# A change to a kernel

A Trainium2 kernel in raw Bass. Each change is traced through the code before it is run; then its result is given, and at the end why.

## The inputs

From the reference program:

~~~python
D_MODEL = 1024
BATCH = 1
SEQ = 512
DEPTH = 1
GRID_W = 64
CTX_LEN = 256
D_MIX = D_MODEL
GLA_WIDTH = D_MIX // 2
GLA_HEADS = 4
GLA_DV = GLA_WIDTH // GLA_HEADS
GLA_DK = GLA_DV // 2
GLA_QK = GLA_HEADS * GLA_DK
GLA_LOWRANK = 16
GLA_TAU = 16.0
GLA_CHUNK = 64
SC_WIDTH = D_MIX - GLA_WIDTH
D_FF = 2816
EPS = 1e-6
COL_K = 0
COL_V = COL_K + GLA_QK
COL_AF = COL_V + GLA_WIDTH
COL_AB = COL_AF + GLA_LOWRANK
COL_Q = COL_AB + GLA_LOWRANK
COL_OG = COL_Q + GLA_QK
COL_SB = COL_OG + GLA_WIDTH
COL_SC = COL_SB + SC_WIDTH
COL_SX = COL_SC + SC_WIDTH
D_IN = COL_SX + SC_WIDTH
POOL_WINDOWS = (2, 4, 8, 16)
N_POOL_GROUPS = len(POOL_WINDOWS)
POOL_WIDTH = D_MODEL
POOL_GROUP = POOL_WIDTH // N_POOL_GROUPS
HEAD_DIM = 64
N_Q_HEADS = D_MODEL // HEAD_DIM
N_KV_HEADS = 2
GQA_GROUP = N_Q_HEADS // N_KV_HEADS
WINDOW = 128
BLOCK = 128
ROPE_DIM = HEAD_DIM // 4
ROPE_THETA = 500000.0
Q_WIDTH = N_Q_HEADS * HEAD_DIM
KV_WIDTH = N_KV_HEADS * HEAD_DIM
CONV_WIDTH = 3
def setup_inputs(seed=0):
    out = dict(first_inputs(seed))
    for name, value in second_inputs(seed + 1).items():
        if name != "x":
            out[name + "_2"] = value
    return out
def setup_inputs(seed=0):
    import zlib
    import numpy as np
    out = dict(_drawn_inputs(seed))
    spreads = {}
    factors = {'b_af': 3.888,
     'b_ab': 5.084,
     'g_head': 3.786,
     'b_sc': 8.0,
     'b_cf': 8.0,
     'attn_norm_2': 2.886,
     'b_gate_2': 3.86,
     'q_norm_2': 8.0,
     'k_norm_2': 8.0,
     'sinks_2': 52.571,
     'conv_b_2': 5.133,
     'ffn_norm_2': 3.351}
    for name, (base, spread) in spreads.items():
        noise = np.random.default_rng([zlib.crc32(name.encode()), seed]).standard_normal(out[name].shape)
        drawn = base * np.exp(spread * noise) if base else spread * noise
        out[name] = jnp.asarray(drawn.astype(out[name].dtype))
    for name, factor in factors.items():
        out[name] = (out[name] * factor).astype(out[name].dtype)
    return out
~~~

## The kernel

This version passes the check below. Parts that the changes do not touch are left out, as marked.

~~~python
import concourse.bass as bass
from concourse import mybir
from contextlib import ExitStack
import numpy as np
F32 = mybir.dt.float32
F32R = mybir.dt.float32r
I32 = mybir.dt.int32
ALU = mybir.AluOpType
ACT = mybir.ActivationFunctionType
AX = mybir.AxisListType
P = 128
D = 1024
T = 512
TC = 256
KT = D // P
EPS = 1e-6
GH, DK, DV = 4, 64, 128
TAU = 16.0
CHUNKS = T // P
ALL_CHUNKS = (T + TC) // P
FF = 2816
FT = FF // P
GRID = 64
ROWS = T // GRID
QH, HD = 16, 64
KV = 2
NQK = QH + KV
HALF_ROPE = 8
BLOCKS = T // P
# ... lines 30 to 52 left out
LEVELS = [64, 32, 16, 8, 4, 2, 1]
# ... lines 54 to 90 left out
class Order:
# ... lines 92 to 96 left out
    def wait(self):
# ... lines 98 to 103 left out
def build_program(nc, a, out):
    ctx = ExitStack()
    scope = [ctx]
    def sb(name, shape, dt=F32):
        return scope[-1].enter_context(nc.sbuf_tensor(name, shape, dt))
    held = [0]
    def region(kb, *groups):
        made = {}
        for group in groups:
            with ExitStack() as g:
                used = 0
                for name, shape, dt in group:
                    made[name] = g.enter_context(nc.sbuf_tensor(name, shape, dt))
                    used += int(np.prod(shape[1:])) * (1 if dt == mybir.dt.uint8 else 4)
                assert used <= kb * 1024, (group[0][0], used / 1024)
        held[0] += 1
        sb(f"region_{held[0]}", [P, kb * 256])
        return made
    xT = sb("xT", [P, KT, T])
# ... lines 123 to 128 left out
    cond = sb("cond", [P, KT, 2])
    mod = sb("mod", [P, 48, 2])
    scale_in = sb("scale_in", [P, 3, KT])
# ... lines 132 to 137 stand in the diff
    sinks = sb("sinks", [P, QH])
    positions = sb("positions", [P, BLOCKS], I32)
# ... lines 140 to 147 stand in the diff
                ("ada_acc_1", [P, 512], F32)],
               [("kd", [P, BLOCKS, 2 * P], F32), ("v2", [P, BLOCKS, P], F32), ("pt_sb", [P, 2, 512], F32),
                ("o_tok", [P, 2, 512], F32)])
    M = {}
    with ExitStack() as mix1:
# ... lines 153 to 164 left out
        M |= region(6, [("par_rows", [P, PAR_TILES, P], F32)], [("al", [33, T + TC], F32), ("gw", [33, 512], F32)],
                    [("c_sc", [P, T], F32), ("c_p", [P, T], F32), ("c_acc", [P, T], F32)])
        scope.pop()
# ... lines 168 to 181 stand in the diff
        scope.pop()
    sb("region_mixers_and_ffn", [P, 96 * 256])
    norm_sq, norm_acc, norm_root, norm_rinv, norm_t, g_e, g_z, g_att, g_qe, ada_acc_1, kd, v2, pt_sb, o_tok = N.values()
    hc_hi, hc_lo, ys_hi, ys_lo, p1, p2, yg_hi, yg_lo = (M[k] for k in (
        "hc_hi", "hc_lo", "ys_hi", "ys_lo", "p1", "p2", "yg_hi", "yg_lo"))
    x_tok, v_tok, B, mo, G, og, SS, ctxT, k_ctx, s_tmp, oT, ada = (M[k] for k in (
        "x_tok", "v_tok", "B", "mo", "G", "og", "SS", "ctxT", "k_ctx", "s_tmp", "oT", "ada"))
# ... lines 189 to 197 stand in the diff
    def column(name, i=0, n=1):
        return par[:, bass.ds(PAR[name] + i, n)]
# ... lines 200 to 209 left out
    def S(name):
        if name not in sems:
            sems[name] = ctx.enter_context(nc.semaphore(name))
        return sems[name]
# ... lines 214 to 227 left out
    EARLY = 6
# ... lines 229 to 245 left out
    FIRST, at = {}, 0
    for name, n, _, _ in PHASES:
        FIRST[name] = at
        at += n
    UNITS = at
# ... lines 251 to 261 left out
    def load_par_rows(engine, half):
        engine.wait_ge(S("rows_cleared"), 1)
        for name, first, n, src in PAR_LOADS[half::2]:
# ... lines 265 to 279 stand in the diff
        return FIRST["pool"] + p if p < 4 else FIRST["pool_late"] + p - 4
    def gate_parts(s):
        return [(EARLY + i // 3, i % 3) for i in (2 * s, 2 * s + 1) if i < 3 * (16 - EARLY)]
# ... lines 283 to 298 stand in the diff
    @block.sync
    def _(sp):
        def load_unit(u, slot, source):
            src, n = source
# ... lines 303 to 347 left out
        for n, (k0, k1, t0, t1) in enumerate(OUT_GROUPS):
            sp.wait_ge(S("result_copied"), n + 1)
            cols = slice(k0 * P, k1 * P)
# ... lines 351 to 354 left out
    def _(pool):
        HEAD_COLUMNS = 16
        def split(u, slot, loads):
# ... lines 358 to 365 left out
            pool.tensor_tensor(w_lo[:, slot % 2, :], raw[:, slot, :], w_hi[:, slot % 2, :].bitcast(F32),
                               ALU.subtract).then_inc(S("lo_split"), 1)
        pool.wait_ge(S("consts_loaded"), 16)
        def stream(first, end):
            turns = (end - first) // 4
            with pool.Fori(0, turns) as turn:
                for u in range(first, first + 4):
# ... lines 373 to 399 stand in the diff
            nc.tensor.matmul(dst, lhs_hi, rhs_hi, start=first, stop=False)
            nc.tensor.matmul(dst, lhs_hi, rhs_lo, start=False, stop=False)
            return nc.tensor.matmul(dst, lhs_lo, rhs_hi, start=False, stop=last)
        def wait_unit(u):
            pe.wait_ge(S("lo_split"), u + 1)
        def channels(dst, slot, hi, lo, tiles=range(KT), first=0, last=KT - 1):
# ... lines 406 to 433 left out
        def ada_sum(chunk):
# ... lines 435 to 437 left out
            for i in range(4):
                mm = nc.tensor.matmul(ps[:, 1, 4 * chunk + i:4 * chunk + i + 1], ada_acc[chunk % 2][:, i * P:(i + 1) * P],
# ... lines 440 to 449 stand in the diff
            for t in range(n // P):
                mm = nc.tensor.matmul(ps[:, stat_bank(k), t * P:(t + 1) * P], token_rinv[:, k, t:t + 1].broadcast_to([P, P]),
                                      const("ident", P), start=True, stop=True)
            mm.then_inc(S(done), 1)
        def sum_tiles(k, bank_free):
            pe.wait_ge(*bank_free)
            for m in range(KT):
                pe.wait_ge(S("norm_squared"), KT * k + m + 1)
                nc.tensor.matmul(ps[:, 7, :], const("mean").broadcast_to([P, P]), norm_sq[:, m % 2, :], start=(m == 0), stop=(m == KT - 1))\
                    .then_inc(S("norm_ss" if m == KT - 1 else "square_used"), 1)
        pe.wait_ge(S("consts_loaded"), 16)
        for n in range(14):
# ... lines 462 to 469 left out
            for r in range(4):
                if n < 8:
                    src = x_tok[:, r, n * P:(n + 1) * P]
                elif n < 10:
                    if r == 3:
                        continue
                    src = par_rows[:, 3 * (n - 8) + r, :]
                else:
                    k = 2 * (n - 10) + r // 2
                    src = x_tok[:, CHUNKS + r % 2, k * P:(k + 1) * P]
                mm = nc.tensor.transpose(ps[:, n % 6, r * P:(r + 1) * P], src, const("ident", P))
# ... lines 481 to 687 left out
        sum_tiles(3, (S("rinv_ready"), 3))
        def ffn(i, up, down, modulation, between):
# ... lines 690 to 711 left out
            for m in range(KT):
                for i, (k0, n) in enumerate(DOWN_PIECES):
# ... lines 714 to 721 left out
                    mm.then_inc(S("units_done"), 1)
                    between(m, i)
                if m == 0:
                    pe.wait_ge(S("taps_done"), base + FT)
                    pe.wait_ge(S("gated"), base + FT)
# ... lines 727 to 735 stand in the diff
                for kk in range(n_k):
                    k = n_k * i + kk
                    if first_wait:
                        pe.wait_ge(*h_done(3, k))
# ... lines 740 to 749 stand in the diff
            if part == 0:
                wait_unit(u)
# ... lines 752 to 758 stand in the diff
        for p in range(8):
            u = pool_unit(p)
            wait_unit(u)
            pe.wait_ge(S("qkv_copied"), 5 + p if p < 4 else 8)
            if p >= 4:
                pe.wait_ge(S("pool_copied"), p - 3)
            channels(ps[:, 4 + p % 4, :], u % 2, h_hi, h_lo).then_inc(S("units_done"), 1)
            if p == 3:
                for s in range(2):
                    for part in range(3):
                        gate_part(s, part)
        for s in range(1, EARLY):
            for part in range(3) if s > 1 else ():
                gate_part(s, part)
# ... lines 773 to 779 stand in the diff
                    pe.wait_ge(S("kd_ready"), 1)
                for r in range(4):
                    src = qkv[:, n // 2, (4 * (n % 2) + r) * P:(4 * (n % 2) + r + 1) * P] if n < 8 else \
                        kd[:, r, (n - 8) * P:(n - 7) * P]
                    mm = nc.tensor.transpose(ps[:, 2 + n % 2, r * P:(r + 1) * P], src, const("ident", P))
                mm.then_inc(S("q_turned"), 1)
        pe.wait_ge(S("pool_copied"), 8)
        for i in range(2):
            u = FIRST["wpool"] + i
            wait_unit(u)
            for n in range(4):
# ... lines 791 to 801 left out
        def scores(s):
# ... lines 803 to 808 left out
            for i in range(4):
                h = 4 * g + i
                rows = slice((h % 2) * HD, (h % 2) * HD + HD)
                dst = ps[:, 2 + i % 2, (i // 2) * 256 + (0 if n else P):(i // 2) * 256 + 256]
# ... lines 813 to 854 left out
        for s in range(STEPS):
# ... lines 856 to 863 left out
            if len(parts) > 1:
# ... lines 865 to 871 stand in the diff
            wait_unit(u)
# ... lines 873 to 876 left out
            mm.then_inc(S("units_done"), 1)
# ... lines 878 to 883 left out
                mm = nc.tensor.transpose(ps[:, OUT_BANKS[n], r * P:(r + 1) * P], xT[:, k, t * P:(t + 1) * P], const("ident", P))
# ... lines 885 to 895 left out
    def _(act):
        order = Order(act, S("scalar_order"))
        def activate(*args, **kw):
            return nc.scalar.activation(*args, **kw)
        act.dma_start(cst[:, :], a["consts"]).then_inc(S("consts_loaded"), 16)
        load_par_rows(act, 0)
        def square(k, m, src, wait, n=T):
            wait(m)
            dst = norm_sq[:, m % 2, 0:n]
            if k in TILED:
# ... lines 906 to 912 stand in the diff
                if k >= 1:
# ... lines 914 to 920 stand in the diff
        def root(k, n=T):
            act.wait_ge(S("norm_ss"), k + 1)
            if k in TILED:
                activate(norm_root[:, :], ps[:, 7, :], ACT.Sqrt, bias=const("eps")).then_inc(S("norm_rooted"), 1)
                return
            activate(token_root[:, k, 0:n // P], ps[:, stat_bank(k), 0:n // P], ACT.Sqrt, bias=const("eps")).then_inc(S("norm_rooted"), 1)
        def shifted(i, m, dst, shift, n=T):
# ... lines 928 to 964 left out
        def copy_k(j):
            act.wait_ge(S("units_done"), FIRST["k"] + j + 1)
            bank = 2 - 2 * j
# ... lines 968 to 1025 left out
        def query_decay(c):
# ... lines 1027 to 1030 left out
            activate(g_qe[:, :].rearrange("p (h t) -> p h t", h=GH), B[:, :, c * P:(c + 1) * P], ACT.Exp,
                     scale=1.0 / TAU).then_inc(S("qe_decay"), 1)
# ... lines 1033 to 1084 left out
        head_square(CHUNKS - 1)
        head_roots(CHUNKS - 1)
# ... lines 1087 to 1102 stand in the diff
            root(k)
            for m in range(KT):
                shifted(i, m, h_hi, shift)
        modulate(3, 2, lambda m: mod[:, 24 + m, 0:1], 0)
        def ffn_pair(i, up, j, s, n):
            if i == 0:
                act.wait_ge(S("units_done"), j * 2 + (FIRST[up] + 1))
# ... lines 1110 to 1112 left out
            activate(f_acc[:, s, :], ps[:, 2 * s, :] if i == 0 else norm_t[:, s, :], ACT.Identity,
                     scale=column("w_cf_a", j + 4 * FT) if i == 0 else column("conv_w_2_b", j),
                     bias=column("b_cf" if i == 0 else "conv_b_2", j)).then_inc(S("centered"), 1)
            if i == 1:
                act.wait_ge(S("f_ready"), n + 1)
                act.wait_ge(S("up_scaled"), j * 2 + 2)
                activate(f_act[:, s, :], norm_sq[:, s, :], ACT.Identity, scale=column("conv_w_2_b", j + FT),
                         bias=column("conv_b_2", j + FT)).then_inc(S("centered_val"), 1)
# ... lines 1121 to 1123 left out
            activate((f_act if i == 0 else f_acc)[:, s, :], f_acc[:, s, :], ACT.Silu).then_inc(S("silu_done"), 1)
            act.wait_ge(S("gated"), n + 1)
            activate(f_hi[:, bass.ds(j, 1), :].rearrange("p a t -> p (a t)"), f_act[:, s, :], ACT.Copy).then_inc(S("f_hi_ready"), 1)
        def ffn(i, up):
            with act.Fori(0, FT // 2) as turn:
                activate(small[:, 84 + i:85 + i], const("one"), ACT.Silu).then_inc(S("silu_loaded"), 1)
# ... lines 1130 to 1171 stand in the diff
                activate(qT[:, 4 * (n % 2):4 * (n % 2) + 4, (n // 2) * P:(n // 2 + 1) * P],
                         ps[:, 2 + n % 2, :].rearrange("p (k t) -> p k t", k=4), ACT.Copy).then_inc(S("qT_copied"), 1)
            else:
                activate(kT[:, n - 8, :], ps[:, 2 + n % 2, :], ACT.Copy).then_inc(S("qT_copied"), 1)
        def turned_and_gates(i):
            turned(2 * i)
            turned(2 * i + 1)
            for s in (0, 1) if i == 0 else (i + 1,):
# ... lines 1180 to 1187 stand in the diff
        turned_and_gates(4)
        STEPS = 4 * BLOCKS
        def stat(s, i):
            n = (s // 4) % 2
# ... lines 1192 to 1224 left out
        for k in range(KT):
            if k % 4 == 0:
                act.wait_ge(S("y2_sum"), k // 4 + 1)
            activate(y2_hi[:, k, :], qT[:, k, :], ACT.Copy).then_inc(S("y2_hi_ready"), 1)
        load_sqrt(1)
        for m in range(KT):
            act.wait_ge(*x_done(2, m))
# ... lines 1232 to 1239 stand in the diff
            used = (k1 - k0) * (t1 + 1 - t0) * P
            activate(result[:, t0:t1 + 1, k0 * P:k1 * P], ps[:, OUT_BANKS[n], 0:used].rearrange("p (t d) -> p t d", t=t1 + 1 - t0),
                     ACT.Copy).then_inc(S("result_copied"), 1)
    @block.vector
    def _(dve):
        order = Order(dve, S("vector_order"))
        vec = nc.vector
# ... lines 1247 to 1249 left out
        for n in range(14):
            dve.wait_ge(S("turned"), n + 1)
            if n < 8:
                dst, src = xT[:, n, :], ps[:, n % 6, :]
            elif n < 10:
                dst, src = par[:, 3 * (n - 8) * P:3 * (n - 7) * P], ps[:, n % 6, 0:3 * P]
            else:
                dst, src = ctxT[:, 2 * (n - 10):2 * (n - 10) + 2, :].rearrange("p k t -> p (k t)"), ps[:, n % 6, :]
            vec.tensor_copy(dst, src).then_inc(S("turned_out"), 1)
            if n == 9:
# ... lines 1260 to 1271 stand in the diff
            dve.wait_ge(S("norm_rooted"), k + 1)
            if k in TILED:
                vec.reciprocal(norm_rinv[:, :], norm_root[:, :]).then_inc(S("rinv_ready"), 1)
                return
            vec.reciprocal(token_rinv[:, k, 0:n // P], token_root[:, k, 0:n // P]).then_inc(S("norm_inverted"), 1)
# ... lines 1277 to 1289 left out
        def modulated(k, i, src, scale, shift, hi, lo, n=T):
            dve.wait_ge(S("rinv_ready"), k + 1)
            rinv = norm_rinv[:, :] if k in TILED else ps[:, stat_bank(k), 0:n]
            for m in range(KT):
                scaled(i, m, src, scale, n, rinv)
                if m >= 1:
                    low_part(i, m - 1, hi, lo, shift, n)
            low_part(i, KT - 1, hi, lo, shift, n)
# ... lines 1298 to 1483 left out
        up, down = slice(0, DK), slice(DK, P)
# ... lines 1485 to 1523 left out
        def gated_residual(k, r, gate, mo_tile, hs):
            invert(k)
            dve.wait_ge(S("rinv_ready"), k + 1)
            dve.wait_ge(*h_done(hs, KT - 2))
            dve.wait_ge(*h_done(hs, KT - 1))
            for m in range(KT + 1):
                if m < KT:
                    if m >= 2:
                        dve.wait_ge(*x_done(r, m - 2))
                    src = mo_tile if m == 0 else ps[:, m - 1, :]
                    vec.scalar_tensor_tensor(norm_t[:, m % 2, :], src, gate_out[:, gate, m:m + 1], norm_rinv[:, :],
                                             ALU.mult, ALU.mult).then_inc(S("branch_normed"), 1)
                if m % 2:
                    dve.wait_ge(S("branch_normed"), KT * r + m)
                    vec.tensor_tensor(xT[:, m - 1, :], xT[:, m - 1, :], norm_t[:, (m - 1) % 2, :], ALU.add)\
                        .then_inc(S("x_ready"), 1)
# ... lines 1540 to 1587 left out
        def ffn(i, up):
            with dve.Fori(0, FT // 2) as turn:
                order.start(turn, 2 * (7 if i == 0 else 3), FT // 2)
                for s in range(2):
# ... lines 1592 to 1602 stand in the diff
            order.done(ins)
            order.wait()
# ... lines 1605 to 1611 left out
        for part in two_pi_parts():
            link(vec.scalar_tensor_tensor(trig[:, 1, :], trig[:, 0, :], -part, trig[:, 1, :], ALU.mult, ALU.add))
        below_pi = float(np.nextafter(np.float32(np.pi), np.float32(0)))
# ... lines 1615 to 1656 stand in the diff
                order.done(vec.tensor_copy(nxt[:, 0:d], cur[:, 0:d]))
                link(vec.tensor_tensor(nxt[:, d:], cur[:, d:], cur[:, :T - d], ALU.add))
# ... lines 1659 to 1661 left out
            c0 = CONST["inv_count"] + 16 * g
            link(vec.tensor_tensor(res[:, 0:16], cur[:, 0:16], cst[:, c0:c0 + 16], ALU.mult))
# ... lines 1664 to 1669 stand in the diff
                    dve.wait_ge(S("mixed"), 3 * i + n + 1)
                else:
                    dve.wait_ge(S("units_done"), FIRST["wpool"] + i + 1)
# ... lines 1673 to 1676 left out
        def maxima(s):
            n, g = s // 4, s % 4
            keys = slice(0 if n else P, 2 * P)
            stat = att_stat[:, n % 2]
# ... lines 1681 to 1690 left out
            hs = slice(4 * g, 4 * g + 4)
# ... lines 1692 to 1695 left out
        def outputs(n):
            stat = att_stat[:, n % 2]
# ... lines 1698 to 1709 left out
        def pool_gated(k):
            dve.wait_ge(S("gate_tanh"), k + 1)
            vec.scalar_tensor_tensor(ya[:, k, :], ga[:, k, :], 1.0, ya[:, k, :], ALU.add, ALU.mult).then_inc(S("pool_gated"), 1)
        def attention_gated(k, tok):
            link(vec.scalar_tensor_tensor(qT[:, k, tok], ga[:, k, tok], 1.0, qT[:, k, tok], ALU.add, ALU.mult))
# ... lines 1715 to 1720 stand in the diff
                maxima(s + 1)
# ... lines 1722 to 1729 stand in the diff
                    dve.wait_ge(S("bT_copied"), 2 * BLOCKS - 2)
                for k in ((0, 1, 2, 3), (4, 5), (6,))[s - STEPS + 3]:
                    dve.wait_ge(S("gate_tanh"), 9 + k)
                    order.done(attention_gated(k, slice(0, T - P)))
        outputs(BLOCKS - 1)
        dve.wait_ge(S("gate_tanh"), 16)
        order.done(attention_gated(KT - 1, slice(0, T - P)))
        for half in range(2):
            dve.wait_ge(S("bT_copied"), 2 * BLOCKS - 1 + half)
            attention_gated(slice(4 * half, 4 * half + 4), slice(T - P, T)).then_inc(S("y2_sum"), 1)
        for k in range(KT):
            dve.wait_ge(S("y2_hi_ready"), k + 1)
            vec.tensor_tensor(y2_lo[:, k, :], qT[:, k, :], y2_hi[:, k, :].bitcast(F32), ALU.subtract).then_inc(S("y2_ready"), 1)
# ... lines 1743 to 1751 stand in the diff
        dve.wait_ge(S("rinv_ready"), 7)
        ffn(1, "up2")
        for m in range(KT):
            dve.wait_ge(*down_ready("down2", m))
            vec.tensor_tensor(xT[:, m, :], xT[:, m, :], ps[:, (m + 7) % 8, :], ALU.add).then_inc(S("final_ready"), 1)
# ... lines 1757 to 1763 left out
def kernel(**inputs):
# ... lines 1765 to 1774 left out
    result = run_bass_kernel_spmd(nc, [{f"in_{name}": x for name, x in arrays.items()}], core_ids=[0])
    return result.results[0]["out"].reshape(1, T, D)
~~~

## The check

Each version is built for the chip and then run in the instruction-level simulator with its race detector on. The run must end, and the outputs must be finite and agree with the reference within bounds. A version can fail by a data race, a semaphore race, a deadlock, NaN or inf, wrong values, a read of memory that it has not written, or a refusal by the build. The simulator fills memory that was never written with NaN and refuses most reads of bytes that still belong to an earlier tile.

## Change 1, to the kernel above

~~~diff
--- before.py
+++ after.py
@@ -132,6 +132,7 @@
     gate_out = sb("gate_out", [P, 2, KT])
     dec = sb("dec", [P, GH, ALL_CHUNKS])
     small = sb("small", [P, 96])
+    head_eps = sb("head_eps", [P, BLOCKS])
     token_root, token_rinv = sb("token_root", [P, 7, 4]), sb("token_rinv", [P, 7, 4])
     head_root, head_rinv = sb("head_root", [P, CHUNKS, GH]), sb("head_rinv", [P, CHUNKS, GH])
     head_norms = sb("head_norms", [P, 2, HD])
@@ -140,8 +141,9 @@
     half_gate_bias = sb("half_gate_bias", [P, 16])
     trig = sb("trig", [P, 6, BLOCKS * HALF_ROPE])
     att_stat = sb("att_stat", [P, 2, 5, QH])
-    H = region(32, [("h_hi", [P, KT, T], F32R), ("h_lo", [P, KT, T], F32R)], [("result", [P, BLOCKS, D], F32)])
-    h_hi, h_lo, result = H["h_hi"], H["h_lo"], H["result"]
+    H = region(32, [("h_hi", [P, KT, T], F32R), ("h_lo", [P, KT, T], F32R)], [("result", [P, BLOCKS, D], F32)],
+               [("mo2", [P, KT, T], F32)])
+    h_hi, h_lo, result, mo2 = H["h_hi"], H["h_lo"], H["result"], H["mo2"]
     N = region(14, [("norm_sq", [P, 2, T], F32), ("norm_acc", [P, T], F32), ("norm_root", [P, T], F32),
                     ("norm_rinv", [P, T], F32), ("norm_t", [P, 2, T], F32)],
                [("g_e", [P, 2, T], F32), ("g_z", [P, 2, T], F32), ("g_att", [P, T], F32), ("g_qe", [P, T], F32),
@@ -168,14 +170,14 @@
     with ExitStack() as ffn1:
         scope.append(ffn1)
         M |= region(88, [("f_hi", [P, FT, T], F32R), ("f_lo", [P, FT, T], F32R)])
-        M |= region(8, [("f_acc", [P, 2, T], F32), ("f_act", [P, 2, T], F32)], [("mo2", [P, T], F32)])
+        M |= region(8, [("f_acc", [P, 2, T], F32), ("f_act", [P, 2, T], F32)])
         scope.pop()
     with ExitStack() as mix2:
         scope.append(mix2)
         M |= region(32, [("pl_hi", [P, KT, T], F32R), ("pl_lo", [P, KT, T], F32R)],
                     [("y2_hi", [P, KT, T], F32R), ("y2_lo", [P, KT, T], F32R)])
         M |= region(16, [("ya", [P, KT, T], F32)])
-        M |= region(20, [("qkv", [P, BLOCKS, 1152], F32)], [("ga", [P, KT, T], F32)])
+        M |= region(20, [("qkv", [P, BLOCKS, 1152], F32), ("rinv_2", [P, T], F32)], [("ga", [P, KT, T], F32)])
         M |= region(20, [("squares2", [P, BLOCKS, NQK * HD], F32)], [("qT", [P, KT, T], F32), ("kT", [P, KV, T], F32)])
         M |= region(8, [("rot", [P, 2, BLOCKS * NQK * HALF_ROPE], F32)], [("pw", [P, 4, T], F32)],
                     [("scores_sb", [P, 8, 2 * P], F32)])
@@ -189,9 +191,9 @@
     ada_first = M["ada_first"]
     ada_acc = (M["ada_acc_0"], ada_acc_1)
     par_rows, al, gw, c_sc, c_p, c_acc = (M[k] for k in ("par_rows", "al", "gw", "c_sc", "c_p", "c_acc"))
-    f_hi, f_lo, mo2, f_acc, f_act = (M[k] for k in ("f_hi", "f_lo", "mo2", "f_acc", "f_act"))
-    pl_hi, pl_lo, y2_hi, y2_lo, ya, qkv, ga, squares2, qT, kT, pw, rot, scores_sb = (M[k] for k in (
-        "pl_hi", "pl_lo", "y2_hi", "y2_lo", "ya", "qkv", "ga", "squares2", "qT", "kT", "pw", "rot", "scores_sb"))
+    f_hi, f_lo, f_acc, f_act = (M[k] for k in ("f_hi", "f_lo", "f_acc", "f_act"))
+    pl_hi, pl_lo, y2_hi, y2_lo, ya, qkv, rinv_2, ga, squares2, qT, kT, pw, rot, scores_sb = (M[k] for k in (
+        "pl_hi", "pl_lo", "y2_hi", "y2_lo", "ya", "qkv", "rinv_2", "ga", "squares2", "qT", "kT", "pw", "rot", "scores_sb"))
     ps = ctx.enter_context(nc.psum_tensor("ps", [P, 8, 512], F32))
     def const(name, n=1, rows=P):
         return cst[0:rows, CONST[name]:CONST[name] + n]
@@ -265,15 +267,19 @@
             r = PAR[name] + first
             engine.dma_start(par_rows[r % P:r % P + n, r // P, :], src).then_inc(S("par_loaded"), 16)
     def stat_bank(k):
-        return 6 if k == 1 else 7
-    SUMMED = [0, 1, 2, 4, 6]
-    TILED = [3, 5]
+        return {1: 6, 5: 0}.get(k, 7)
+    SUMMED = [0, 1, 2, 4, 5, 6]
+    TILED = [3]
+    ADDS = {0: 7, 1: 7, 2: 6, 4: 6, 5: 7, 6: 7}
+    def added(k, n):
+        return sum(ADDS[j] for j in SUMMED if j < k) + n
     def down_ready(name, m):
         return S("units_done"), FIRST[name] + len(DOWN_PIECES) * (m + 1)
     OUT_GROUPS = [(0, 4, t, t) for t in range(BLOCKS)] + [(4, 7, t, t) for t in range(BLOCKS)] + [(7, 8, 0, BLOCKS - 1)]
     OUT_BANKS = [7, 0, 1, 2, 3, 4, 5, 7, 0]
     def out_ready(m):
         return (S("units_done"), FIRST["out_g"] + m // 2 + 1) if m % 2 else (S("out_done"), m // 2 + 1)
+    HEAD_PARTS = [slice(0, QH // 2), slice(QH // 2, QH), slice(QH, NQK)]
     def gate_unit(s):
         return FIRST["gp_first"] + s if s < 2 else FIRST["gp_early"] + s - 2 if s < EARLY else FIRST["gp"] + s - EARLY
     def pool_unit(p):
@@ -283,16 +289,15 @@
     def gate_done_in(s):
         return next((tile for tile, part in gate_parts(s) if part == 2), None)
     def x_done(r, m):
-        if r < 2:
-            return (S("x_ready_pool" if m % 2 else "x_ready"), KT // 2 * r + m // 2 + 1)
-        return S("x_ready"), KT + m + 1
+        if r == 0:
+            return S("x_ready_pool" if m % 2 else "x_ready"), m // 2 + 1
+        return S("x_ready"), KT // 2 + KT * (r - 1) + m + 1
     def h_done(i, m):
         if i < 2:
             return S("h_ready"), KT * i + m + 1
-        if i == 4:
-            return S("h_ready"), 3 * KT + m + 1
-        half = KT // 2 * (i - 2) + m // 2 + 1
-        return (S("h_ready_pool"), half) if m % 2 else (S("h_ready"), 2 * KT + half)
+        if i >= 3:
+            return S("h_ready"), 2 * KT + KT // 2 + KT * (i - 3) + m + 1
+        return (S("h_ready_pool"), m // 2 + 1) if m % 2 else (S("h_ready"), 2 * KT + m // 2 + 1)
     def normed(m):
         return (norm_t, norm_sq)[(m // 2) % 2][:, m % 2, :]
     block = ctx.enter_context(nc.Block())
@@ -373,27 +378,21 @@
                     split(turn * 4 + u, u % 4, turn * 16 + 16 * (u // 4 + 1))
             for u in range(first + 4 * turns, end):
                 split(u, u % 4, 16 * (u // 4 + 1))
-        def residual_odd(r):
+        def residual_odd():
             for m in range(1, KT, 2):
-                pool.wait_ge(S("branch_normed"), KT * r + m + 1)
+                pool.wait_ge(S("branch_normed"), m + 1)
                 pool.tensor_tensor(xT[:, m, :], xT[:, m, :], norm_t[:, 1, :], ALU.add).then_inc(S("x_ready_pool"), 1)
-        def low_odd(i):
+        def low_odd():
             for m in range(1, KT, 2):
-                if i == 2:
-                    pool.wait_ge(S("shifted"), m // 2 + 1)
-                else:
-                    pool.wait_ge(S("h_hi_ready"), KT * i + m + 1)
+                pool.wait_ge(S("shifted"), m // 2 + 1)
                 pool.tensor_tensor(h_lo[:, m, :], normed(m), h_hi[:, m, :].bitcast(F32), ALU.subtract)\
                     .then_inc(S("h_ready_pool"), 1)
         for u in range(4):
             split(u, u, 16)
         stream(4, FIRST["up"] + 2)
-        residual_odd(0)
-        low_odd(2)
-        stream(FIRST["up"] + 2, FIRST["q2a"] + 2)
-        residual_odd(1)
-        low_odd(3)
-        stream(FIRST["q2a"] + 2, UNITS)
+        residual_odd()
+        low_odd()
+        stream(FIRST["up"] + 2, UNITS)
     @block.tensor
     def _(pe):
         def triple(dst, lhs_hi, lhs_lo, rhs_hi, rhs_lo, first, last):
@@ -440,10 +439,16 @@
                                       const("ones"), start=True, stop=True)
             mm.then_inc(S("ada_out"), 1)
         def sum_squares(k, n):
-            pe.wait_ge(S("norm_added"), 7 * SUMMED.index(k) + 7)
+            pe.wait_ge(S("norm_added"), added(k, ADDS[k]))
+            whole = ADDS[k] == KT - 1
             for t in range(n // P):
                 mm = nc.tensor.matmul(ps[:, stat_bank(k), t:t + 1], norm_acc[:, t * P:(t + 1) * P], const("mean"),
-                                      start=True, stop=True)
+                                      start=(t == 0), stop=whole, skip_group_check=True)
+            if not whole:
+                pe.wait_ge(S("norm_squared"), KT * k + KT)
+                for t in range(n // P):
+                    mm = nc.tensor.matmul(ps[:, stat_bank(k), t:t + 1], norm_sq[:, (KT - 1) % 2, t * P:(t + 1) * P], const("mean"),
+                                          start=False, stop=True, skip_group_check=True)
             mm.then_inc(S("norm_ss"), 1)
         def spread(k, n, done):
             pe.wait_ge(S("norm_inverted"), SUMMED.index(k) + 1)
@@ -727,9 +732,8 @@
         ffn(0, "up", "down", 2, lambda m, i: None)
         pe.wait_ge(S("mo_copied"), 2)
         sum_squares(4, T)
-        spread(4, T, "rinv_spread")
-        sum_tiles(5, (S("rinv_ready"), 5))
-        def token_units(name, n_k, width, bank, first_wait):
+        spread(4, T, "rinv_ready")
+        def token_units(name, n_k, width, bank, first_wait, after=lambda i: None):
             for i in range(KT // n_k):
                 u = FIRST[name] + i
                 wait_unit(u)
@@ -740,10 +744,17 @@
                     for t in range(BLOCKS):
                         mm = tokens(ps[:, bank + t, 0:width], u % 2, h_hi, h_lo, k, kk, width, t, k == 0, k == KT - 1)
                 mm.then_inc(S("units_done"), 1)
+                after(i)
+        def token_stats(i):
+            if i == 0:
+                pe.wait_ge(S("qkv_copied"), 1)
+                sum_squares(5, T)
+            elif i == 1:
+                spread(5, T, "rinv_spread")
         token_units("q2a", 2, 512, 0, True)
-        pe.wait_ge(S("norm_scaled"), 4 * KT)
-        token_units("q2b", 2, 512, 4, False)
+        token_units("q2b", 2, 512, 4, False, token_stats)
         pe.wait_ge(S("qkv_copied"), 4)
+        pe.wait_ge(S("rinv_ready"), 6)
         token_units("kv2", 4, 256, 0, False)
         def gate_part(s, part):
             u = gate_unit(s)
@@ -752,7 +763,7 @@
                 if s < 2:
                     pe.wait_ge(S("qkv_copied"), 16)
                 else:
-                    pe.wait_ge(S("gate_tanh"), s - 1)
+                    pe.wait_ge(S("gate_scaled"), s - 1)
             mm = channels(ps[:, s % 2, :], u % 2, h_hi, h_lo, (range(3), range(3, 6), range(6, 8))[part])
             if part == 2:
                 mm.then_inc(S("units_done"), 1)
@@ -773,7 +784,7 @@
             for n in (2 * s - 2, 2 * s - 1):
                 if n == 0:
                     pe.wait_ge(S("qkv_copied"), 16)
-                    pe.wait_ge(S("qk_ready"), 1)
+                    pe.wait_ge(S("qk_ready"), 2)
                 elif n >= 2:
                     pe.wait_ge(S("qT_copied"), n - 1)
                 if n == 8:
@@ -865,7 +876,7 @@
                 gate_part(*parts[1])
             weigh(s)
         turn_outputs(BLOCKS - 1)
-        pe.wait_ge(S("gate_tanh"), 16)
+        pe.wait_ge(S("gate_scaled"), 16)
         pe.wait_ge(S("bT_copied"), 2 * BLOCKS)
         for m in range(KT):
             u = FIRST["out2"] + m
@@ -906,7 +917,7 @@
                 if m >= 2:
                     act.wait_ge(S("square_used"), 7 * TILED.index(k) + m - 1)
                 elif k - 1 in SUMMED:
-                    act.wait_ge(S("norm_added"), 7 * SUMMED.index(k - 1) + 7)
+                    act.wait_ge(S("norm_added"), added(k - 1, ADDS[k - 1]))
                 else:
                     act.wait_ge(S("norm_ss"), k)
             elif m == 0:
@@ -914,7 +925,7 @@
                     act.wait_ge(S("norm_ss"), k)
                 dst = norm_acc[:, 0:n]
             elif m >= 3:
-                act.wait_ge(S("norm_added"), 7 * SUMMED.index(k) + m - 2)
+                act.wait_ge(S("norm_added"), added(k, m - 2))
             activate(dst, src(m), ACT.Square).then_inc(S("norm_squared"), 1)
         def load_sqrt(i):
             activate(small[:, 82 + i:83 + i], const("one"), ACT.Sqrt).then_inc(S("sqrt_loaded"), 1)
@@ -1087,16 +1098,18 @@
         for h in range(GH):
             act.wait_ge(S("head_gated"), 2)
             activate(yg_hi[:, h, :], oT[:, h, :], ACT.Copy).then_inc(S("y_hi_ready"), 1)
-        def post_squares(k, wait, first_tile):
+        def post_squares(k, wait, kept, tiles):
             for m in range(KT):
                 square(k, m, lambda m: ps[:, (m + 7) % 8, :], wait)
-                if m == 0:
-                    activate(first_tile, ps[:, 7, :], ACT.Copy).then_inc(S("mo_copied"), 1)
+                if m < tiles:
+                    activate(kept[:, m, :], ps[:, (m + 7) % 8, :], ACT.Copy).then_inc(S("mo_copied"), 1)
             root(k)
-            act.wait_ge(S("rinv_spread"), k // 2)
-            activate(norm_rinv[:, :], ps[:, 7, :], ACT.Copy).then_inc(S("rinv_ready"), 1)
+        def copy_rinv(k, dst):
+            act.wait_ge(S("rinv_spread"), {2: 1, 5: 2, 6: 3}[k])
+            activate(dst, ps[:, stat_bank(k), :], ACT.Copy).then_inc(S("rinv_ready"), 1)
         act.wait_ge(S("y_ready"), 8)
-        post_squares(2, lambda m: act.wait_ge(*out_ready(m)), mo[:, 0, :])
+        post_squares(2, lambda m: act.wait_ge(*out_ready(m)), mo, 1)
+        copy_rinv(2, norm_rinv[:, :])
         def modulate(k, i, shift, residual):
             for m in range(KT):
                 square(k, m, lambda m: xT[:, m, :], lambda m: act.wait_ge(*x_done(residual, m)))
@@ -1130,42 +1143,51 @@
                 for s in range(2):
                     ffn_pair(i, up, turn * 2 + s, s, turn * 2 + (s + FT * i))
         ffn(0, "up")
+        act.wait_ge(S("angles_ready"), 1)
+        activate(trig[:, 4, :], trig[:, 2, :], ACT.Sin).then_inc(S("sines_ready"), 1)
+        activate(trig[:, 5, :], trig[:, 3, :], ACT.Sin, scale=-1.0, bias=const("half_pi")).then_inc(S("sines_ready"), 1)
         load_sqrt(0)
-        post_squares(4, lambda m: act.wait_ge(*down_ready("down", m)), mo2[:, :])
-        modulate(5, 3, lambda m: const("zero"), 1)
+        post_squares(4, lambda m: act.wait_ge(*down_ready("down", m)), mo2, KT)
+        for m in range(KT):
+            act.wait_ge(*x_done(1, m))
+            activate(h_hi[:, m, :], xT[:, m, :], ACT.Copy, scale=column("attn_norm_2", m)).then_inc(S("h_hi_ready"), 1)
+        for m in range(KT):
+            square(5, m, lambda m: xT[:, m, :], lambda m: act.wait_ge(*x_done(1, m)))
+        def head_squares(i):
+            cols = HEAD_PARTS[i]
+            cols = slice(cols.start * HD, cols.stop * HD)
+            for t in range(BLOCKS):
+                act.wait_ge(S("qkv_copied"), 4 * i + t + 1 if i < 2 else 2 * t + 9)
+                activate(squares2[:, t, cols], qkv[:, t, cols], ACT.Square).then_inc(S("qk_squared"), 1)
+        def head_part_roots(i):
+            act.wait_ge(S("qk_summed"), i + 1)
+            act.wait_ge(S("head_eps_ready"), 1)
+            for t in range(BLOCKS):
+                v = small[:, t * NQK + HEAD_PARTS[i].start:t * NQK + HEAD_PARTS[i].stop]
+                activate(v, v, ACT.Sqrt, bias=head_eps[:, t:t + 1], scale=1.0 / HD).then_inc(S("qk_rooted"), 1)
         for n, (name, cols) in enumerate((("q2a", slice(0, 512)), ("q2b", slice(512, 1024)))):
             act.wait_ge(S("units_done"), FIRST[name] + 4)
             for t in range(BLOCKS):
                 activate(qkv[:, t, cols], ps[:, 4 * n + t, :], ACT.Copy).then_inc(S("qkv_copied"), 1)
+            head_squares(n)
+            if n == 0:
+                root(5)
+            head_part_roots(n)
+            if n == 0:
+                copy_rinv(5, rinv_2[:, :])
         act.wait_ge(S("units_done"), FIRST["kv2"] + 2)
         for t in range(BLOCKS):
             activate(qkv[:, t, 1024:1152], ps[:, t, 0:P], ACT.Copy).then_inc(S("qkv_copied"), 1)
-            activate(v2[:, t, :], ps[:, t, P:2 * P], ACT.Copy).then_inc(S("qkv_copied"), 1)
-        act.wait_ge(S("angles_ready"), 1)
-        activate(trig[:, 4, :], trig[:, 2, :], ACT.Sin).then_inc(S("sines_ready"), 1)
-        activate(trig[:, 5, :], trig[:, 3, :], ACT.Sin, scale=-1.0, bias=const("half_pi")).then_inc(S("sines_ready"), 1)
-        act.wait_ge(S("qkv_copied"), 16)
-        for t in range(BLOCKS):
-            activate(squares2[:, t, :], qkv[:, t, :], ACT.Square).then_inc(S("qk_squared"), 1)
-        def pool_copy(p):
-            act.wait_ge(S("units_done"), pool_unit(p) + 1)
-            if p >= 2:
-                act.wait_ge(S("pooled"), p - 1)
-            activate(pw[:, p % 2, :], ps[:, 4 + p % 4, :], ACT.Copy).then_inc(S("pool_copied"), 1)
+            activate(v2[:, t, :], ps[:, t, P:2 * P], ACT.Copy, scale=token_rinv[:, 5, t:t + 1]).then_inc(S("qkv_copied"), 1)
+        head_squares(2)
+        head_part_roots(2)
         def pool_hi(p):
             act.wait_ge(S("pooled"), p + 1)
             g = p // 2
             activate(pl_hi[:, p, :], pw[:, 2 + (g + 1) % 2, :], ACT.Copy).then_inc(S("pl_hi_ready"), 1)
-        act.wait_ge(S("qk_summed"), 1)
-        activate(small[:, 0:72], small[:, 0:72], ACT.Sqrt, bias=const("eps"), scale=1.0 / HD).then_inc(S("qk_rooted"), 1)
-        act.wait_ge(S("qk_ready"), 1)
-        pool_copy(0)
-        pool_copy(1)
         def gate(s):
-            act.wait_ge(S("units_done"), gate_unit(s) + 1)
-            if s >= 8:
-                act.wait_ge(S("pool_gated"), s - 7)
-            activate(ga[:, s % 8, :], ps[:, s % 2, :], ACT.Tanh, scale=0.5, bias=half_gate_bias[:, s:s + 1]).then_inc(S("gate_tanh"), 1)
+            act.wait_ge(S("gate_scaled"), s + 1)
+            activate(ga[:, s % 8, :], ga[:, s % 8, :], ACT.Tanh, scale=0.5, bias=half_gate_bias[:, s:s + 1]).then_inc(S("gate_tanh"), 1)
         def turned(n):
             act.wait_ge(S("q_turned"), n + 1)
             if n < 8:
@@ -1180,8 +1202,6 @@
                 gate(s)
         for p in range(8):
             pool_hi(p)
-            if p + 2 < 8:
-                pool_copy(p + 2)
             if p >= 5:
                 turned_and_gates(p - 5)
         turned_and_gates(3)
@@ -1232,8 +1252,7 @@
             activate(h_hi[:, m, :], xT[:, m, :], ACT.Copy, scale=column("ffn_norm_2", m)).then_inc(S("h_hi_ready"), 1)
             square(6, m, lambda m: xT[:, m, :], lambda m: act.wait_ge(*x_done(2, m)))
         root(6)
-        act.wait_ge(S("rinv_spread"), 3)
-        activate(norm_rinv[:, :], ps[:, 7, :], ACT.Copy).then_inc(S("rinv_ready"), 1)
+        copy_rinv(6, norm_rinv[:, :])
         ffn(1, "up2")
         for n, (k0, k1, t0, t1) in enumerate(OUT_GROUPS):
             act.wait_ge(S("result_turned"), n + 1)
@@ -1260,12 +1279,12 @@
                 vec.memset(gw[:, :], 0.0).then_inc(S("gw_cleared"), 1)
                 vec.memset(al[32:33, :], 1.0).then_inc(S("gw_cleared"), 1)
         def add_squares(k, n=T):
-            for m in range(1, KT):
+            for m in range(1, ADDS[k] + 1):
                 add_square(k, m, n)
         def add_square(k, m, n):
             dve.wait_ge(S("norm_squared"), KT * k + m + 1)
             if m >= 2:
-                dve.wait_ge(S("norm_added"), 7 * SUMMED.index(k) + m - 1)
+                dve.wait_ge(S("norm_added"), added(k, m - 1))
             vec.tensor_tensor(norm_acc[:, 0:n], norm_acc[:, 0:n], norm_sq[:, m % 2, 0:n], ALU.add)\
                 .then_inc(S("norm_added"), 1)
         def invert(k, n=T):
@@ -1592,11 +1611,6 @@
                     ffn_pair(i, up, turn * 2 + s, s, turn * 2 + (s + FT * i))
                 order.end()
         ffn(0, "up")
-        add_squares(4)
-        dve.wait_ge(S("mo_copied"), 2)
-        gated_residual(4, 1, 1, mo2[:, :], 2)
-        invert(5)
-        modulated(5, 3, lambda m: xT[:, m, :], lambda m: column("attn_norm_2", m), lambda m: const("zero"), h_hi, h_lo)
         dve.wait_ge(S("heads_loaded"), 64)
         t4 = lambda i: trig[:, i, :].rearrange("p (t f) -> p t f", f=HALF_ROPE)
         def link(ins):
@@ -1615,42 +1629,76 @@
         link(vec.tensor_scalar(trig[:, 2, :], trig[:, 1, :], below_pi, -below_pi, ALU.min, ALU.max))
         link(vec.tensor_scalar(trig[:, 3, :], trig[:, 2, :], -1.0, None, ALU.mult))
         vec.tensor_tensor(trig[:, 3, :], trig[:, 3, :], trig[:, 2, :], ALU.max).then_inc(S("angles_ready"), 1)
-        link(vec.tensor_scalar(head_norms[:, 0, :], head_norms[:, 0, :], HD ** -0.5, None, ALU.mult))
+        link(vec.tensor_scalar(head_norms[:, 1, :], head_norms[:, 1, :], HD ** -0.5, None, ALU.mult))
+        turned = 2 * HALF_ROPE
+        link(vec.tensor_tensor(head_norms[:, 1, turned:], head_norms[:, 1, turned:], head_norms[:, 0, turned:], ALU.mult))
         link(vec.tensor_scalar(half_gate_bias[:, :], column("b_gate_2", 0, 16), 0.5, None, ALU.mult))
+        add_squares(4)
+        invert(4)
+        dve.wait_ge(S("rinv_ready"), 5)
+        def plain_low(i, m, gain):
+            dve.wait_ge(S("h_hi_ready"), KT * i + m + 1)
+            vec.scalar_tensor_tensor(h_lo[:, m, :], xT[:, m, :], column(gain, m), h_hi[:, m, :].bitcast(F32),
+                                     ALU.mult, ALU.subtract).then_inc(S("h_ready"), 1)
+        for m in range(KT):
+            dve.wait_ge(S("mo_copied"), m + 2)
+            vec.scalar_tensor_tensor(norm_t[:, m % 2, :], mo2[:, m, :], gate_out[:, 1, m:m + 1], ps[:, 7, :],
+                                     ALU.mult, ALU.mult).then_inc(S("branch_normed"), 1)
+            if m >= 1:
+                plain_low(3, m - 1, "attn_norm_2")
+            dve.wait_ge(S("branch_normed"), KT + m + 1)
+            vec.tensor_tensor(xT[:, m, :], xT[:, m, :], norm_t[:, m % 2, :], ALU.add).then_inc(S("x_ready"), 1)
+        plain_low(3, KT - 1, "attn_norm_2")
+        add_squares(5)
+        invert(5)
+        vec.scalar_tensor_tensor(head_eps[:, :], token_root[:, 5, :], EPS, token_root[:, 5, :], ALU.mult, ALU.mult)\
+            .then_inc(S("head_eps_ready"), 1)
         heads = lambda t: t.rearrange("p t (h e) -> p t h e", e=HD)
-        dve.wait_ge(S("qk_squared"), BLOCKS)
-        vec.tensor_reduce(small[:, 0:72], squares2[:, :, :].rearrange("p t (h e) -> p (t h) e", e=HD), AX.X, ALU.add)\
-            .then_inc(S("qk_summed"), 1)
-        dve.wait_ge(S("qk_rooted"), 1)
-        link(vec.reciprocal(small[:, 0:72], small[:, 0:72]))
-        q3 = qkv[:, :, :].rearrange("p t (h e) -> p (t h) e", e=HD)
-        link(vec.tensor_tensor(q3, q3, small[:, 0:72].unsqueeze(2).broadcast_to([P, 72, HD]), ALU.mult))
-        for i, hs in ((0, slice(0, QH)), (1, slice(QH, NQK))):
-            v = heads(qkv[:, :, :])[:, :, hs, :]
-            w = head_norms[:, i:i + 1, :].unsqueeze(1).broadcast_to([P, BLOCKS, hs.stop - hs.start, HD])
+        def head_part(i):
+            hs = HEAD_PARTS[i]
+            n = hs.stop - hs.start
+            stat = small[:, 0:BLOCKS * NQK].rearrange("p (t h) -> p t h", t=BLOCKS)[:, :, hs]
+            q = heads(qkv[:, :, :])[:, :, hs, :]
+            dve.wait_ge(S("qk_squared"), BLOCKS * (i + 1))
+            vec.tensor_reduce(stat, heads(squares2[:, :, :])[:, :, hs, :], AX.X, ALU.add).then_inc(S("qk_summed"), 1)
+            dve.wait_ge(S("qk_rooted"), BLOCKS * (i + 1))
+            link(vec.reciprocal(stat, stat))
+            link(vec.tensor_tensor(q, q, stat.unsqueeze(3).broadcast_to([P, BLOCKS, n, HD]), ALU.mult))
+            which, v = (0, q[:, :, :, 0:turned]) if i < 2 else (1, q)
+            w = head_norms[:, which:which + 1, 0:v.shape[-1]].unsqueeze(1).broadcast_to([P, BLOCKS, n, v.shape[-1]])
             link(vec.tensor_tensor(v, v, w, ALU.mult))
-        x1, x2 = (heads(qkv[:, :, :])[:, :, :, i * HALF_ROPE:(i + 1) * HALF_ROPE] for i in range(2))
-        r1, r2 = (rot[:, i, :].rearrange("p (t h f) -> p t h f", t=BLOCKS, f=HALF_ROPE) for i in range(2))
-        sin, cos = (t4(4 + i).unsqueeze(2).broadcast_to([P, BLOCKS, NQK, HALF_ROPE]) for i in range(2))
-        dve.wait_ge(S("sines_ready"), 2)
-        link(vec.tensor_tensor(r1, x1, sin, ALU.mult))
-        link(vec.tensor_tensor(r2, x2, sin, ALU.mult))
-        link(vec.tensor_tensor(x1, x1, cos, ALU.mult))
-        link(vec.tensor_tensor(x2, x2, cos, ALU.mult))
-        link(vec.tensor_tensor(x1, x1, r2, ALU.subtract))
-        vec.tensor_tensor(x2, x2, r1, ALU.add).then_inc(S("qk_ready"), 1)
-        dve.wait_ge(S("qk_ready"), 1)
+            x1, x2 = (q[:, :, :, j * HALF_ROPE:(j + 1) * HALF_ROPE] for j in range(2))
+            r1, r2 = (rot[:, j, :].rearrange("p (t h f) -> p t h f", t=BLOCKS, f=HALF_ROPE)[:, :, hs, :] for j in range(2))
+            sin, cos = (t4(4 + j).unsqueeze(2).broadcast_to([P, BLOCKS, n, HALF_ROPE]) for j in range(2))
+            dve.wait_ge(S("sines_ready"), 2)
+            link(vec.tensor_tensor(r1, x1, sin, ALU.mult))
+            link(vec.tensor_tensor(r2, x2, sin, ALU.mult))
+            link(vec.tensor_tensor(x1, x1, cos, ALU.mult))
+            link(vec.tensor_tensor(x2, x2, cos, ALU.mult))
+            link(vec.tensor_tensor(x1, x1, r2, ALU.subtract))
+            vec.tensor_tensor(x2, x2, r1, ALU.add).then_inc(S("qk_ready"), 1)
+        for i in range(3):
+            head_part(i)
+        dve.wait_ge(S("qk_ready"), 3)
         for t in range(BLOCKS):
             kh = qkv[:, t, 1024:1152].rearrange("p (h e) -> p h e", e=HD)
             for i in range(2):
                 ins = vec.tensor_copy(kd[:, t, :].rearrange("p (h i e) -> p h i e", h=KV, i=2)[:, :, i, :], kh)
         ins.then_inc(S("kd_ready"), 1)
+        def gate_scale(s):
+            dve.wait_ge(S("units_done"), gate_unit(s) + 1)
+            vec.tensor_tensor(ga[:, s % 8, :], ps[:, s % 2, :], rinv_2[:, :], ALU.mult).then_inc(S("gate_scaled"), 1)
         for p in range(8):
             g = p // 2
-            dve.wait_ge(S("pool_copied"), p + 1)
+            if p == 4:
+                gate_scale(0)
+                gate_scale(1)
             if p >= 1:
                 dve.wait_ge(S("pl_ready"), p)
             u = pw[:, p % 2, :]
+            dve.wait_ge(S("units_done"), pool_unit(p) + 1)
+            vec.tensor_tensor(u, ps[:, 4 + p % 4, :], rinv_2[:, :], ALU.mult).then_inc(S("pool_copied"), 1)
+            dve.wait_ge(S("pool_copied"), p + 1)
             cur = u
             for i in range(g + 1):
                 d, nxt = 1 << i, pw[:, 2 + i % 2, :]
@@ -1664,6 +1712,8 @@
             vec.tensor_tensor(res[:, 0:16], res[:, 0:16], u[:, 0:16], ALU.subtract).then_inc(S("pooled"), 1)
             dve.wait_ge(S("pl_hi_ready"), p + 1)
             vec.tensor_tensor(pl_lo[:, p, :], res, pl_hi[:, p, :].bitcast(F32), ALU.subtract).then_inc(S("pl_ready"), 1)
+        for s in range(2, EARLY):
+            gate_scale(s)
         for i in range(2):
             for n in range(4):
                 if n < 3:
@@ -1715,6 +1765,8 @@
             return vec.tensor_tensor(qT[:, k, tok], qT[:, k, tok], ya[:, k, tok], ALU.add)
         maxima(0)
         for s in range(STEPS):
+            if s and gate_done_in(s - 1):
+                gate_scale(gate_done_in(s - 1))
             if s and s % 4 == 0:
                 outputs(s // 4 - 1)
             if s + 1 < STEPS:
@@ -1722,8 +1774,8 @@
             if s == 0:
                 for k in range(EARLY):
                     pool_gated(k)
-            elif gate_done_in(s - 1) in (6, 7):
-                pool_gated(gate_done_in(s - 1))
+            elif s >= 2 and gate_done_in(s - 2) in (6, 7):
+                pool_gated(gate_done_in(s - 2))
             if s >= STEPS - 3:
                 if s == STEPS - 3:
                     dve.wait_ge(S("pool_gated"), 8)
@@ -1743,9 +1795,7 @@
         for m in range(KT):
             dve.wait_ge(S("units_done"), FIRST["out2"] + m + 1)
             vec.tensor_tensor(xT[:, m, :], xT[:, m, :], ps[:, (m + 7) % 8, :], ALU.add).then_inc(S("x_ready"), 1)
-            dve.wait_ge(S("h_hi_ready"), 4 * KT + m + 1)
-            vec.scalar_tensor_tensor(h_lo[:, m, :], xT[:, m, :], column("ffn_norm_2", m), h_hi[:, m, :].bitcast(F32),
-                                     ALU.mult, ALU.subtract).then_inc(S("h_ready"), 1)
+            plain_low(4, m, "ffn_norm_2")
             if m >= 1:
                 add_square(6, m, T)
         invert(6)
~~~

### Trace

1. The hunks in order:
 - `head_eps` [P,4] is new.
 - `mo2` becomes [P,8,512], a third group of region H over `h_hi`, and leaves the f region. `rinv_2` is added behind `qkv`, in the region whose other group is `ga`.
 - `stat_bank(5)` becomes 0. `TILED` is [3]. `ADDS`, `added` and `HEAD_PARTS` are new. `x_done` and `h_done` are recounted.
 - Pool keeps only `residual_odd()` and `low_odd()`, for the first FFN.
 - PE: `sum_squares` may take tile 7 straight from `norm_sq`; `spread(4)` signals `rinv_ready`; `token_stats` runs inside q2b; gates wait on `gate_scaled`; transposes wait for `qk_ready` 2.
 - ACT: all 8 tiles are copied to `mo2`, h becomes unnormalised, roots are taken per head part, `v2` is scaled, pool copies leave, and `gate` is in place on `ga`.
 - DVE: trig comes earlier, then a new residual loop, `head_part`, `gate_scale`, and pool copies scaled by `rinv_2`.

2. Space. `qkv` is 4·1152·4 = 18432 bytes and `rinv_2` 2048, together 20480, equal to 20·1024, so the assert holds. `mo2` takes 16384 of H's 32768. `head_eps` adds 16 bytes. No refusal here.

3. Is `mo2` overwritten too early, since it lies on `h_hi`? ACT writes `h_hi[:, m, :]` after `x_done(1,m)`, which is `x_ready` 4+m+1. DVE increments that after `branch_normed` 8+m+1, and so after its read of `mo2[:, m, :]`. The `mo2` writes follow `down_ready`, after every up matmul on PE. Closed by `act.wait_ge(*x_done(1, m))`.

4. `norm_t` slot reuse: does m=2 write slot 0 before the add of m=0 has read it? At m=1 `plain_low(3, 0)` waits `h_hi_ready` 25, which ACT gives after `x_ready` 5, the add of m=0. The middle and last trips follow the same chain. Closed.

5. Counts.
 - `h_ready`: 8+8+4 = 20, then 21..28 for i=3 and 29..36 for i=4, as in `h_done`.
 - `x_ready`: 4, then 5..12, then 13..20.
 - `mo_copied`: 1, then 2..9; the DVE loop waits 2..9.
 - `rinv_ready`: 3 by ACT, 4 by DVE, 5 by PE, 6 and 7 by ACT, each ordered behind the one before. `rinv_spread` reaches 1, 2, 3 for k = 2, 5, 6.
 - `norm_inverted` for 4, 5, 6 is 4, 5, 6.
 All agree.

6. Accumulation in `sum_squares(4)`: `start=(t == 0)` clears the bank's bits, columns 1..3 then overwrite, and the second loop adds tile 7. The Trainium skill's PSUM page describes exactly this: a matmul without `first_mm` overwrites where the bit is clear and adds where it is set. `norm_sq` slot 1 is next written for k=5, after `norm_ss` 5. For k=2, the next square waits on `x_done(0, m)`, and ACT has already passed `root(2)`. Closed.

7. Banks. DVE reads bank 7 in the residual loop; q2b writes bank 7 only after q2a has waited for `h_done(3, 7)`, given by the last `plain_low`. Bank 0 takes the k=5 statistic after `qkv_copied` 1. kv2 reuses bank 0 after `rinv_ready` 6, which follows the `rinv_2` copy. Closed.

8. Does a cycle of waits form? ACT reaches `head_part_roots(0)` after `root(5)`; DVE reaches `head_part(0)` after `invert(5)`, which needs only `root(5)`. PE's `spread(5)` needs that invert. `copy_rinv(5)` waits on PE in q2b, which needs none of ACT's later work. No cycle. `rinv_2` is written before `qk_rooted` 8, which DVE waits for before its pool work.

9. Arithmetic. `head_eps` is EPS·root². q divided by sqrt(mean(q²)+EPS·root²) equals the normalised q under EPS, so the row factor cancels. The `v2`, gate and pool paths carry the factor explicitly. Folding both head-norm vectors into k's unrotated columns leaves their product unchanged. Sound.

10. `ga` lies over `qkv`, because both start their groups in the same region. `ga[:, 0, :]` is bytes 0..2047 and `ga[:, 1, :]` 2048..4095. `qkv[:, 0, 0:512]` is 0..2047, and its columns 512..1023 are 2048..4095. The removed ACT line wrote `ga` from PSUM in `gate(s)`, inside `turned_and_gates(i)` after `turned(2 * i)` and `turned(2 * i + 1)`, which wait on `q_turned`. That wait protected the transposes' source. The writer is now DVE.

11. Who orders `gate_scale(0)` behind the transposes of `qkv[:, 0, ...]`? Its only wait is `dve.wait_ge(S("units_done"), gate_unit(s) + 1)`. PE runs `gate_part(0, ·)` and `gate_part(1, ·)` at p == 3, then pool units 4..7, and only then, at s = 1, transposes n = 0 and 1, which read `qkv[:, 0, 0:512]` and `qkv[:, 0, 512:1024]`. So the awaited unit completes before the protected reads are issued.

12. Could another DVE wait cover it? `gate_scale(0)` stands at p == 4. Before it DVE has waited `pl_ready` up to 3, `units_done` up to pool unit 3 and `pl_hi_ready` up to 4. ACT gives that `pl_hi_ready` from `pool_hi(3)`, while its first `turned` comes after `pool_hi(5)`. None implies `q_turned`. In the other direction, transpose n = 0 waits for `qkv_copied` 16 and `qk_ready` 2, not for `gate_scaled`. PE's pool unit 7 needs `pool_copied` 4, given at the start of DVE's p = 3, so both sides are simply unordered.

13. The later gates. `gate_scale(2)` writes bytes 4096..6143, over t = 1, whose row starts at 4608. PE issues transposes n = 2, 3 after `gate_part(2, ·)` in the same s, so the `units_done` wait again precedes the reads. Trips 3 to 5 rest on the same wait; where DVE is late, only timing separates them. ACT's `gate(s)` still sits after `turned`, but it follows the DVE write instead of guarding it.

14. Weighing. Steps 3 to 9 close. Steps 10 to 13 leave an overwrite of `qkv` by DVE through `ga` with no semaphore between it and PE's transposes. The lack of order holds on every schedule; wrong q values would follow only if the write lands first. The forecast is a data race in SBUF, first met at `gate_scale(0)` or `gate_scale(1)` against transposes 0 and 1.

Verdict before the run: it fails with a data race (chance of passing: 6 in 100).

### Result

The version failed with a data race.

~~~text
RaceCondition: Single-core race (core 0)
READ(qkv) without proper synchronization with prior op WRITE(ga) which is DVE instruction #777, but this READ is only synchronized with DVE instructions through #768.
Prior Instruction I-8427 : DVE TensorTensor wait:S[units_done]>=116 out=[dt.float32@ga_set:[[4096, 128], [1, 512]]] in=[dt.float32@ps_set:[[4096, 128], [1, 512]], dt.float32@rinv_2_set:[[512, 128], [1, 512]]] op=AluOpType.mult  update:S[gate_scaled]++1
Current Instruction I-4072 :  PE Matmult wait:S[qk_ready]>=2 out=[dt.float32@ps_set+1024:[[4096, 128], [1, 128]]] in=[dt.float32@cst_set:[[737, 128], [1, 128]], dt.float32@qkv_set:[[4608, 128], [1, 128]]] start_tensor_calc=True stop_tensor_calc=True is_transpose=True tile_size=(128, 128) tile_position=(0, 0) 
~~~

## Trying a fix

Steps 10 to 13 found it: DVE #777 writes `ga`, bytes shared with `qkv`, at `units_done` 116, unordered with transpose I-4072. Slot s needs `q_turned` s+1. Step 8 missed a cycle: ACT's `gate(2)` precedes `pool_hi(7)`, yet `gate_scale(2)` follows DVE's wait for `pl_hi_ready` 8.

~~~diff
--- before.py
+++ after.py
@@ -1688,4 +1688,6 @@
         def gate_scale(s):
             dve.wait_ge(S("units_done"), gate_unit(s) + 1)
+            if s < 8:
+                dve.wait_ge(S("q_turned"), s + 1)
             vec.tensor_tensor(ga[:, s % 8, :], ps[:, s % 2, :], rinv_2[:, :], ALU.mult).then_inc(S("gate_scaled"), 1)
         for p in range(8):
@@ -1694,4 +1696,6 @@
                 gate_scale(0)
                 gate_scale(1)
+            if p == 7:
+                gate_scale(2)
             if p >= 1:
                 dve.wait_ge(S("pl_ready"), p)
@@ -1713,5 +1717,5 @@
             dve.wait_ge(S("pl_hi_ready"), p + 1)
             vec.tensor_tensor(pl_lo[:, p, :], res, pl_hi[:, p, :].bitcast(F32), ALU.subtract).then_inc(S("pl_ready"), 1)
-        for s in range(2, EARLY):
+        for s in range(3, EARLY):
             gate_scale(s)
         for i in range(2):
~~~

Slot s ends at byte 2048·(s+1), and transposes up to n = s cover every query column below it, so the waits order all eight overlays. Transposes 0 and 1 need neither ACT copies nor `gate_scaled`; transpose 2 needs only `qT_copied` 1, given before p = 7. With `gate_scale(2)` at p = 7, ACT reaches `pool_hi(7)`. No space or count changes. The remaining risk is the left-out attention code, where ACT's gate calls now wait for DVE. Chance of passing: 80 in 100.

The patched version passed the check.

The pass confirms the `q_turned` waits and the earlier `gate_scale(2)` together; neither was run alone, nor the patched version on a chip. It cures the fault. DVE gives up overlap: at p == 4 it waits for transposes behind pool units 4 to 7. The forecast's "need neither ACT copies" is false: transposes 0 and 1 wait `qkv_copied` 16. "Needs only `qT_copied` 1" is false too: `gate_part(2, 0)` precedes transpose 2 and waits `gate_scaled` 1.

## Why change 1 failed

Where two engines touch the same SBUF bytes and at least one writes them, waits on semaphores must order the accesses, directly or through a chain: the race report and the code give the rule. Before the change ACT wrote `ga` itself, after `turned` had waited on `q_turned`. The overview page of the Trainium skill calls unsynchronised access a real hazard, so a chip could transpose gate values as q (not run). The second fault's rule follows from in-order queues: an engine must not wait for work that another engine reaches only after a later step of the first.

The trace in hindsight. The forecast was right, and steps 10 to 12 decided it.

Step 13 is false in "only timing separates them": trips 3 to 5 do rest on `units_done`, but there that wait is enough. Gate 3's unit follows transposes 2 and 3 on PE, and gates 4 and 5 follow transposes 4 and 5. Step 13 also misses that in the failing version DVE reaches `gate_scale(2)` only after `pl_hi_ready` 8, which lies behind `turned(2)` and `turned(3)`. So only gates 0 and 1 were exposed there; with `gate_scale(2)` at p == 7, gate 2 needs its `q_turned` wait as well, while from gate 3 on the wait repeats PE's order.

Step 8's "No cycle" and step 14's "Steps 3 to 9 close" are false, for the cycle that the try names. No run reported that deadlock, since the race stopped the only run of the failing version; it is read from the code. The rest of steps 2 to 9 is consistent with the pass of the patched version, which keeps the lines they rest on.

To carry over. When a write into an overlaid buffer moves to another engine, check that its write is ordered, directly or through other waits, after the old tenant's last readers, and follow every in-order queue that now waits for the moved write for a cycle.
